# Shared iota table across the select and gates stages, more one-hot weighting on the scalar engine, and a reordered start and tail of loads in the value stage

A Trainium2 kernel in raw Bass, reviewed for correctness before it was run.

## The reference

~~~python
import math
import jax
import jax.numpy as jnp
from jax import lax
import numpy as np
D_MODEL = 1024
BATCH = 1
SEQ = 1024
DEPTH = 1
HEAD_DIM = 64
HEADS_PER_GROUP = 4
DILATION_GROUPS = ((128, 1), (512, 4), (2048, 16))
N_GROUPS = len(DILATION_GROUPS)
ATTN_WIDTH = N_GROUPS * HEADS_PER_GROUP * HEAD_DIM
ATTN_OUT = HEADS_PER_GROUP * HEAD_DIM
ROPE_THETA = 500000.0
ROPE_DIM = HEAD_DIM // 4
NEG_BIG = -1e30
HYENA_WIDTH = D_MODEL // 2
HYENA_ORDER = 2
HYENA_EMB = 33
HYENA_BANDS = (HYENA_EMB - 1) // 2
HYENA_FILTER_HIDDEN = 64
HYENA_SHORT = 3
HYENA_DECAY_SHORT_PCT = 0.3
HYENA_DECAY_LONG_PCT = 1.5
HYENA_DECAY_TARGET = 1e-2
HYENA_FILTER_INIT = 0.05
PEER_HEADS = 8
PEER_NKEYS = 128
PEER_EXPERTS = PEER_NKEYS * PEER_NKEYS
PEER_KEY_DIM = 128
PEER_TOPK = 16
PEER_CHUNK = 128
N_BRANCH = 2
IN_WIDTH = (HYENA_ORDER + 1) * HYENA_WIDTH + 3 * ATTN_WIDTH + N_BRANCH * D_MODEL
DN_ALPHA = (2.0 * DEPTH) ** 0.25
DN_BETA = (8.0 * DEPTH) ** -0.25
ADA_INIT = 0.2
LN_EPS = 1e-5
kernel_name = 'hybrid_hyena_dilated_attn_peer_encoder'
def layer_norm(x, g, b):
    xf = x.astype(jnp.float32)
    mu = jnp.mean(xf, axis=-1, keepdims=True)
    var = jnp.mean(jnp.square(xf - mu), axis=-1, keepdims=True)
    y = (xf - mu) * lax.rsqrt(var + LN_EPS) * g.astype(jnp.float32) + b.astype(jnp.float32)
    return y.astype(x.dtype)
def short_conv(z, w, b):
    zp = jnp.pad(z, ((0, 0), (1, 1), (0, 0)))
    return zp[:, :-2] * w[0] + zp[:, 1:-1] * w[1] + zp[:, 2:] * w[2] + b
def hyena_filters(L, f1_w, f1_b, f1_freq, f2_w, f2_b, f2_freq, f3_w):
    f32 = jnp.float32
    t = jnp.linspace(0.0, 1.0, L, dtype=f32)[:, None]
    w = 2.0 * math.pi * jnp.arange(L, dtype=f32)[:, None] / L
    f = jnp.linspace(1e-4, HYENA_BANDS - 1, HYENA_BANDS, dtype=f32)[None, :]
    z = jnp.concatenate([t, jnp.cos(f * w), -jnp.sin(f * w)], axis=-1)
    h = jnp.sin(f1_freq.astype(f32) * (z @ f1_w.astype(f32) + f1_b.astype(f32)))
    h = jnp.sin(f2_freq.astype(f32) * (h @ f2_w.astype(f32) + f2_b.astype(f32)))
    h = (h @ f3_w.astype(f32)).reshape(L, 2, HYENA_ORDER, HYENA_WIDTH)
    max_decay = math.log(HYENA_DECAY_TARGET) / HYENA_DECAY_SHORT_PCT
    min_decay = math.log(HYENA_DECAY_TARGET) / HYENA_DECAY_LONG_PCT
    deltas = jnp.linspace(min_decay, max_decay, HYENA_WIDTH, dtype=f32)
    decay = jnp.exp(-t * jnp.abs(deltas)[None, :])
    h = h * decay[:, None, None, :]
    fwd, bwd = h[:, 0], h[:, 1]
    k2 = jnp.concatenate([fwd, jnp.zeros((1, HYENA_ORDER, HYENA_WIDTH), f32), bwd[:0:-1]], axis=0)
    return jnp.fft.rfft(k2, axis=0)
def long_conv(z, kf, bias):
    L = z.shape[1]
    zf = jnp.fft.rfft(z.astype(jnp.float32), n=2 * L, axis=1)
    y = jnp.fft.irfft(zf * kf[None], n=2 * L, axis=1)[:, :L]
    return (y + z.astype(jnp.float32) * bias.astype(jnp.float32)).astype(z.dtype)
def hyena_mixer(p_h, conv_w, conv_b, f1_w, f1_b, f1_freq, f2_w, f2_b, f2_freq, f3_w, bias):
    zc = short_conv(p_h, conv_w, conv_b)
    v, x1, x2 = jnp.split(zc, 3, axis=-1)
    K = hyena_filters(p_h.shape[1], f1_w, f1_b, f1_freq, f2_w, f2_b, f2_freq, f3_w)
    z = v
    for o, gate in enumerate((x1, x2)):
        z = gate * long_conv(z, K[:, o], bias[o])
    return z
def rotary(t, positions):
    f32 = jnp.float32
    inv = ROPE_THETA ** (-jnp.arange(0, ROPE_DIM, 2, dtype=f32) / ROPE_DIM)
    ang = positions.astype(f32)[..., None] * inv
    cos = jnp.cos(ang)[:, :, None, :]
    sin = jnp.sin(ang)[:, :, None, :]
    half = ROPE_DIM // 2
    t1 = t[..., :half].astype(f32)
    t2 = t[..., half:ROPE_DIM].astype(f32)
    out = jnp.concatenate([t1 * cos - t2 * sin, t2 * cos + t1 * sin, t[..., ROPE_DIM:].astype(f32)], axis=-1)
    return out.astype(t.dtype)
def dilated_window_attention(q, k, v, dilation, half):
    B, S, H, E = q.shape
    n = S // dilation
    blk = half
    nb = -(-n // blk)
    n_pad = nb * blk
    f32 = jnp.float32
    def to_blocks(t):
        t = t.reshape(B, n, dilation, H, E).transpose(0, 2, 1, 3, 4)
        t = jnp.pad(t, ((0, 0), (0, 0), (0, n_pad - n), (0, 0), (0, 0)))
        return t.reshape(B, dilation, nb, blk, H, E)
    def windows(t):
        tp = jnp.pad(t, ((0, 0), (0, 0), (1, 1), (0, 0), (0, 0), (0, 0)))
        return jnp.concatenate([tp[:, :, :-2], tp[:, :, 1:-1], tp[:, :, 2:]], axis=3)
    def from_blocks(t):
        t = t.reshape((B, dilation, n_pad) + t.shape[4:])[:, :, :n]
        t = jnp.swapaxes(t, 1, 2)
        return t.reshape((B, S) + t.shape[3:])
    qb = to_blocks(q).astype(f32) * (E ** -0.5)
    kw = windows(to_blocks(k)).astype(f32)
    vw = windows(to_blocks(v)).astype(f32)
    s = jnp.einsum('brnqhe,brnkhe->brnhqk', qb, kw)
    qi = jnp.arange(nb)[:, None] * blk + jnp.arange(blk)[None, :]
    kj = (jnp.arange(nb)[:, None] - 1) * blk + jnp.arange(3 * blk)[None, :]
    mask = (jnp.abs(qi[:, :, None] - kj[:, None, :]) <= half) & (kj[:, None, :] >= 0) & (kj[:, None, :] < n)
    mask = mask[None, None, :, None]
    s = jnp.where(mask, s, NEG_BIG)
    m = jnp.max(s, axis=-1)
    p = jnp.where(mask, jnp.exp(s - m[..., None]), 0.0)
    l = jnp.sum(p, axis=-1)
    acc = jnp.einsum('brnhqk,brnkhe->brnqhe', p, vw)
    acc = from_blocks(acc)
    m = from_blocks(jnp.swapaxes(m, 3, 4))
    l = from_blocks(jnp.swapaxes(l, 3, 4))
    return acc, m, l
def attention_mixer(qkv, positions):
    B, S, _ = qkv.shape
    qkv = qkv.reshape(B, S, 3, N_GROUPS * HEADS_PER_GROUP, HEAD_DIM)
    q = rotary(qkv[:, :, 0], positions)
    k = rotary(qkv[:, :, 1], positions)
    v = qkv[:, :, 2]
    accs, ms, ls = [], [], []
    for g, (window, dilation) in enumerate(DILATION_GROUPS):
        hs = slice(g * HEADS_PER_GROUP, (g + 1) * HEADS_PER_GROUP)
        a, m, l = dilated_window_attention(q[:, :, hs], k[:, :, hs], v[:, :, hs], dilation, window // (2 * dilation))
        accs.append(a)
        ms.append(m)
        ls.append(l)
    ms = jnp.stack(ms)
    wts = jnp.exp(ms - jnp.max(ms, axis=0, keepdims=True))
    num = jnp.sum(wts[..., None] * jnp.stack(accs), axis=0)
    den = jnp.sum(wts * jnp.stack(ls), axis=0)
    out = num / den[..., None]
    return out.reshape(B, S, ATTN_OUT).astype(qkv.dtype)
def peer(u, wq, keys, utab, vtab):
    B, S, D = u.shape
    T = B * S
    xt = u.reshape(T, D)
    q = (xt @ wq).reshape(T, PEER_HEADS, 2, PEER_KEY_DIM)
    s = jnp.einsum('thpe,hpke->thpk', q.astype(jnp.float32), keys.astype(jnp.float32))
    sv, si = lax.top_k(s, PEER_TOPK)
    cand = (sv[:, :, 0, :, None] + sv[:, :, 1, None, :]).reshape(T, PEER_HEADS, PEER_TOPK * PEER_TOPK)
    cidx = (si[:, :, 0, :, None] * PEER_NKEYS + si[:, :, 1, None, :]).reshape(T, PEER_HEADS, PEER_TOPK * PEER_TOPK)
    tv, ti = lax.top_k(cand, PEER_TOPK)
    eidx = jnp.take_along_axis(cidx, ti, axis=-1)
    g = jax.nn.softmax(tv, axis=-1)
    nc = T // PEER_CHUNK
    eidx = eidx.reshape(nc, PEER_CHUNK, PEER_HEADS * PEER_TOPK)
    g = g.reshape(nc, PEER_CHUNK, PEER_HEADS * PEER_TOPK)
    xc = xt.reshape(nc, PEER_CHUNK, D)
    def chunk(args):
        xb, ib, gb = args
        a = jnp.einsum('cd,ced->ce', xb, utab[ib]).astype(jnp.float32)
        coef = (gb * jax.nn.gelu(a, approximate=False)).astype(xb.dtype)
        return jnp.einsum('ce,ced->cd', coef, vtab[ib])
    return lax.map(chunk, (xc, eidx, g)).reshape(B, S, D)
def setup_inputs(seed: int = 0) -> dict:
    key = jax.random.key(seed)
    ks = jax.random.split(key, 32)
    f32 = jnp.float32
    def nrm(k, shape, scale):
        return jax.random.normal(k, shape, f32) * scale
    L, D, HW, HFH = DEPTH, D_MODEL, HYENA_WIDTH, HYENA_FILTER_HIDDEN
    return {
        'x': nrm(ks[0], (BATCH, SEQ, D), 1.0),
        'c': nrm(ks[1], (BATCH, D), 1.0),
        'positions': jnp.broadcast_to(jnp.arange(SEQ, dtype=jnp.int32)[None, :], (BATCH, SEQ)),
        'w_ada': nrm(ks[2], (L, D, 6 * D), ADA_INIT * D ** -0.5),
        'b_ada': nrm(ks[3], (L, 6 * D), 0.02),
        'w_in': nrm(ks[4], (L, D, IN_WIDTH), D ** -0.5),
        'hy_conv_w': nrm(ks[5], (L, HYENA_SHORT, 3 * HW), HYENA_SHORT ** -0.5),
        'hy_conv_b': nrm(ks[6], (L, 3 * HW), 0.02),
        'hy_f1_w': nrm(ks[7], (L, HYENA_EMB, HFH), HYENA_EMB ** -0.5),
        'hy_f1_b': nrm(ks[8], (L, HFH), 0.1),
        'hy_f1_freq': 1.0 + nrm(ks[9], (L, HFH), 0.01),
        'hy_f2_w': nrm(ks[10], (L, HFH, HFH), HFH ** -0.5),
        'hy_f2_b': nrm(ks[11], (L, HFH), 0.1),
        'hy_f2_freq': 1.0 + nrm(ks[12], (L, HFH), 0.01),
        'hy_f3_w': nrm(ks[13], (L, HFH, 2 * HYENA_ORDER * HW), HYENA_FILTER_INIT * HFH ** -0.5),
        'hy_bias': nrm(ks[14], (L, HYENA_ORDER, HW), 1.0),
        'w_branch_hyena': nrm(ks[15], (L, HW, D), HW ** -0.5),
        'w_branch_attn': nrm(ks[16], (L, ATTN_OUT, D), ATTN_OUT ** -0.5),
        'w_out': nrm(ks[17], (L, D, D), DN_BETA * D ** -0.5),
        'ln1_g': 1.0 + nrm(ks[18], (L, D), 0.01),
        'ln1_b': nrm(ks[19], (L, D), 0.01),
        'peer_wq': nrm(ks[20], (L, D, PEER_HEADS * 2 * PEER_KEY_DIM), D ** -0.5),
        'peer_keys': nrm(ks[21], (L, PEER_HEADS, 2, PEER_NKEYS, PEER_KEY_DIM), PEER_KEY_DIM ** -0.5),
        'peer_u': nrm(ks[22], (L, PEER_EXPERTS, D), D ** -0.5),
        'peer_v': nrm(ks[23], (L, PEER_EXPERTS, D), DN_BETA),
        'ln2_g': 1.0 + nrm(ks[24], (L, D), 0.01),
        'ln2_b': nrm(ks[25], (L, D), 0.01),
    }
def reference(x, c, positions, w_ada, b_ada, w_in, hy_conv_w, hy_conv_b, hy_f1_w, hy_f1_b, hy_f1_freq,
              hy_f2_w, hy_f2_b, hy_f2_freq, hy_f3_w, hy_bias, w_branch_hyena, w_branch_attn, w_out,
              ln1_g, ln1_b, peer_wq, peer_keys, peer_u, peer_v, ln2_g, ln2_b):
    hy_cols = (HYENA_ORDER + 1) * HYENA_WIDTH
    attn_cols = 3 * ATTN_WIDTH
    for l in range(DEPTH):
        ada = jax.nn.silu(c) @ w_ada[l] + b_ada[l]
        sh1, sc1, g1, sh2, sc2, g2 = jnp.split(ada[:, None, :], 6, axis=-1)
        u = x * (1.0 + sc1) + sh1
        proj = u @ w_in[l]
        p_h, p_qkv, p_gate = jnp.split(proj, [hy_cols, hy_cols + attn_cols], axis=-1)
        y_h = hyena_mixer(p_h, hy_conv_w[l], hy_conv_b[l], hy_f1_w[l], hy_f1_b[l], hy_f1_freq[l],
                          hy_f2_w[l], hy_f2_b[l], hy_f2_freq[l], hy_f3_w[l], hy_bias[l])
        y_a = attention_mixer(p_qkv, positions)
        gate_h, gate_a = jnp.split(jax.nn.sigmoid(p_gate), 2, axis=-1)
        merged = gate_h * (y_h @ w_branch_hyena[l]) + gate_a * (y_a @ w_branch_attn[l])
        x = layer_norm(DN_ALPHA * x + (1.0 + g1) * (merged @ w_out[l]), ln1_g[l], ln1_b[l])
        u2 = x * (1.0 + sc2) + sh2
        f = peer(u2, peer_wq[l], peer_keys[l], peer_u[l], peer_v[l])
        x = layer_norm(DN_ALPHA * x + (1.0 + g2) * f, ln2_g[l], ln2_b[l])
    return x
_drawn_inputs = setup_inputs
def setup_inputs(seed=0):
    import zlib
    import numpy as np
    out = dict(_drawn_inputs(seed))
    spreads = {}
    factors = {'hy_f1_freq': 7.466, 'hy_f2_freq': 7.204, 'ln2_g': 5.715, 'ln2_b': 5.61}
    for name, (base, spread) in spreads.items():
        noise = np.random.default_rng([zlib.crc32(name.encode()), seed]).standard_normal(out[name].shape)
        drawn = base * np.exp(spread * noise) if base else spread * noise
        out[name] = jnp.asarray(drawn.astype(out[name].dtype))
    for name, factor in factors.items():
        out[name] = (out[name] * factor).astype(out[name].dtype)
    return out
~~~

## The kernel before

This version passed the check below.

Parts that the change does not touch are left out, as marked.

~~~python
import math
from contextlib import ExitStack
import numpy as np
import concourse.bass as bass
from concourse import mybir
F32 = mybir.dt.float32
F32R = mybir.dt.float32r
F16 = mybir.dt.float16
I32 = mybir.dt.int32
U32 = mybir.dt.uint32
ALU = mybir.AluOpType
ACT = mybir.ActivationFunctionType
AX = mybir.AxisListType.X
P = 128
SEQ = 1024
D = 1024
KT = D // P
HALF = 512
HW = 512
HEADS = 12
HD = 64
SLOTS = 4
ROPE = 8
PH = 8
NK = 128
TOPK = 16
ALPHA = 2.0 ** 0.25
EPS = 1e-5
NEG = -1e30
CM_TILES = (3 * HW + 2 * D) // P
HY_TILES = 3 * HW // P
QKV = 3 * HEADS * HD
QC = 384
MAGIC = 1.5 * 2.0 ** 23
TWO_PI = (6.28125, 0.0019340515136718750, 1.2556659146443102e-06)
# ... lines 36 to 58 left out
def cleared_sems(nc, ctx, prefix):
# ... lines 60 to 63 left out
    def sem(name):
        used.append(nc.alloc_semaphore(name=prefix + name))
        return used[-1]
    ctx.callback(clear)
    return sem
def sine_prepare(nc, chain, out, turns, src, bias, freq):
    v = nc.vector
    chain.link(v.tensor_scalar(out, src, bias, freq, ALU.add, ALU.mult))
    wrap(nc, chain, out, turns)
def wrap(nc, chain, x, turns):
    v = nc.vector
    chain.link(v.tensor_scalar(turns, x, 1.0 / (2.0 * math.pi), MAGIC, ALU.mult, ALU.add))
# ... lines 76 to 79 left out
def stage_setup(nc, S, K, T):
    ctx = ExitStack()
    with ctx:
        sb = lambda n, s, d=F32: ctx.enter_context(nc.sbuf_tensor("su_" + n, s, d))
# ... lines 84 to 95 left out
        ps = ctx.enter_context(nc.psum_tensor("su_ps", [64, 2, HALF], F32))
# ... lines 97 to 101 left out
        def _(sp):
# ... lines 103 to 109 left out
            for dst, src in small:
                sp.dma_start(dst, src).then_inc(loads, 16)
            sp.wait_ge(loads, 16 * len(small))
            sp.sem_inc(ready, 1)
        @block.tensor
# ... lines 115 to 158 left out
def stage_spectra(nc, S, K, T):
    ctx = ExitStack()
    with ctx:
        sb = lambda n, s, d=F32: ctx.enter_context(nc.sbuf_tensor("sp_" + n, s, d))
        sem = cleared_sems(nc, ctx, "sp_")
        FT = KT // 2
# ... lines 165 to 174 left out
        ps = ctx.enter_context(nc.psum_tensor("sp_ps", [P, 8, HALF], F32))
# ... lines 176 to 182 left out
        UNITS = 2 * FT
        STEPS = 3 * KT
# ... lines 185 to 289 left out
        def _(dve):
# ... lines 291 to 316 left out
            for o in range(2):
                for lt in range(KT):
# ... lines 319 to 326 left out
                    v.tensor_tensor(pm[:, lt % 2, :, :], slot, decay[:, lt, :].unsqueeze(1).to_broadcast([P, 2, HW]),
                                    ALU.mult).then_inc(*((chain_s, 1) if lt == 0 else (pm_ok, 1)))
                    if lt == 0:
                        ch.n += 1
                        dve.wait_ge(chain_s, ch.n)
                        row = pm[0:1, 0, :, :]
                        ch.link(v.tensor_tensor(row[:, 0, :], row[:, 0, :], row[:, 1, :], ALU.add))
# ... lines 334 to 359 left out
def stage_qkv(nc, S, K, T):
    ctx = ExitStack()
    with ctx:
        sb = lambda n, s, d=F32: ctx.enter_context(nc.sbuf_tensor("pj_" + n, s, d))
        sem = cleared_sems(nc, ctx, "pj_")
        XS, QN, PK, ROT = 4, QKV // QC, 2, 2 * ROPE
        GH = QC // HD
        RN = 4 * KT
# ... lines 368 to 374 left out
        qps = ctx.enter_context(nc.psum_tensor("pj_qps", [P, 4, HALF], F32))
        tps = ctx.enter_context(nc.psum_tensor("pj_tps", [P, 4, HALF], F32))
# ... lines 377 to 382 left out
        PIECES = KT // PK
# ... lines 384 to 449 left out
        def _(act):
# ... lines 451 to 453 left out
            for i in range(QN * KT):
# ... lines 455 to 459 left out
                if i < RN:
                    act.wait_ge(dve_q, i + 1)
                    plain = lambda t: t.rearrange("p (h e) -> p h e", e=HD)[:, :, ROT:HD]
                    nc.scalar.activation(plain(rows[:, s, :]), plain(qps[:, tt % 4, 0:QC]), ACT.Copy).then_inc(act_q, 1)
                else:
                    if i >= RN + 4:
                        act.wait_ge(stored[s], 16 * ((i - RN) // 4))
                    nc.scalar.activation(rows[:, s, :], qps[:, tt % 4, 0:QC], ACT.Copy).then_inc(act_q, 1)
                    act.wait_ge(act_q, i + 1)
                    act.dma_start(S["v"][tt * P:(tt + 1) * P, (n - 4) * QC:(n - 3) * QC], rows[:, s, :]).then_inc(stored[s], 16)
            for s in range(4):
                act.wait_ge(stored[s], 16 * ((QN * KT - RN) // 4))
# ... lines 472 to 519 left out
KEYS = 256 + 256 + 640
def stage_mix(nc, S, K, T):
    ctx = ExitStack()
    with ctx:
        sb = lambda n, s, d=F32: ctx.enter_context(nc.sbuf_tensor("at_" + n, s, d))
# ... lines 525 to 538 left out
        sps = ctx.enter_context(nc.psum_tensor("at_sps", [P, 3 * HALF], F32))
        tps = ctx.enter_context(nc.psum_tensor("at_tps", [P, 3 * HALF], F32))
        cps = ctx.enter_context(nc.psum_tensor("at_cps", [P, 2, HALF], F32))
# ... lines 542 to 555 left out
        U = 2 * SLOTS
        UNITS, HALVES = 4 * U, 2 * CM_TILES
        CUT = 512
# ... lines 559 to 789 left out
def stage_hyena(nc, S, K, T):
    ctx = ExitStack()
    with ctx:
        sb = lambda n, s, d=F32: ctx.enter_context(nc.sbuf_tensor("hy_" + n, s, d))
        sem = cleared_sems(nc, ctx, "hy_")
        yh, xg = K["yh"], K["big"][:, 4:8, :]
        FT = KT // 2
        TS = 6
# ... lines 798 to 804 left out
        ps = ctx.enter_context(nc.psum_tensor("hy_ps", [P, 8, HALF], F32))
# ... lines 806 to 814 left out
        PIECES = 8 * FT
# ... lines 816 to 1007 left out
def stage_merge(nc, S, K, T):
    ctx = ExitStack()
    with ctx:
        sb = lambda n, s, d=F32: ctx.enter_context(nc.sbuf_tensor("me_" + n, s, d))
        sem = cleared_sems(nc, ctx, "me_")
        NH, NY = 4, 6
# ... lines 1014 to 1021 left out
        ps = ctx.enter_context(nc.psum_tensor("me_ps", [P, 8, HALF], F32))
# ... lines 1023 to 1052 left out
        def _(pe):
            pe.sem_inc(mm, 4)
            pe.wait_ge(y_lo, NY)
            with pe.Fori(0, KT // 2) as i:
                for s in range(2):
# ... lines 1058 to 1060 left out
                    for a, (lo, hi) in enumerate(((0, NH), (NH, NY))):
                        for h in range(2):
                            cut = slice(h * HALF, (h + 1) * HALF)
                            for c in range(lo, hi):
                                last = product3(nc, ps[:, 4 * s + 2 * a + h, :], (w_h[:, s, c, :], w_l[:, s, c, :]),
                                                (y_h[:, c, cut], y_l[:, c, cut]), c == lo, c == hi - 1)
                        last.then_inc(mm, 1)
        @block.scalar
        def _(act):
# ... lines 1070 to 1073 left out
            with act.Fori(0, KT // 2) as i:
                for s in range(2):
                    n = 2 * i + s
                    act.wait_ge(w_in[s], 32 * (i + 1))
                    act.wait_ge(mm, 2 * n + 2)
                    nc.scalar.activation(w_h[:, s, :, :], w[:, s, :, :], ACT.Copy).then_inc(w_hi, 1)
                    act.wait_ge(g_in[s], 32 * (i + 1))
# ... lines 1081 to 1084 left out
        def _(dve):
# ... lines 1086 to 1092 left out
            with dve.Fori(0, KT // 2) as i:
                ch.loop(i, 2 * 3)
                for s in range(2):
                    n = 2 * i + s
                    dve.wait_ge(g_ok, n + 1)
                    for a in range(2):
                        dve.wait_ge(mm, 2 * n + 5 + a)
                        ch.link(v.tensor_tensor(tmp[:, a, :], ps[:, 4 * s + 2 * a:4 * s + 2 * a + 2, :].rearrange("p a b -> p (a b)"),
                                                gate[:, s, a, :], ALU.mult))
# ... lines 1102 to 1121 left out
def stage_out(nc, S, K, T):
    ctx = ExitStack()
    with ctx:
        sb = lambda n, s, d=F32: ctx.enter_context(nc.sbuf_tensor("ou_" + n, s, d))
# ... lines 1126 to 1131 left out
        ps = ctx.enter_context(nc.psum_tensor("ou_ps", [P, 4, HALF], F32))
        tps = ctx.enter_context(nc.psum_tensor("ou_tps", [P, 4, HALF], F32))
# ... lines 1134 to 1141 left out
        def _(sp):
            for n in range(KT):
                if n >= 2:
                    sp.wait_ge(x_used, n + 1)
                sp.dma_start(x[:, n % 2, :], rows(T["x"], n)).then_inc(x_in[n % 2], 16)
                if n == 1:
                    sp.dma_start(ln[:, :, :], T["ln"][0:2, :].partition_broadcast(P)).then_inc(ln_in, 16)
        @block.gpsimd
        def _(pool):
# ... lines 1151 to 1155 left out
        def _(pe):
            def project(n):
# ... lines 1158 to 1160 left out
                for h in range(2):
                    for k in range(KT):
                        last = product3(nc, ps[:, 2 * s + h, :], (m_h[:, n, k, :], m_l[:, n, k, :]),
                                        (w_h[:, k, h * HALF:(h + 1) * HALF], w_l[:, k, h * HALF:(h + 1) * HALF]),
                                        k == 0, k == KT - 1)
                last.then_inc(mm, 1)
            def turn(n):
                s = n % 2
# ... lines 1169 to 1184 left out
        def _(act):
# ... lines 1186 to 1190 left out
            for n in range(KT):
# ... lines 1192 to 1194 left out
                act.wait_ge(row_ok, n + 1)
                act.dma_start(rows(S["x1"], n), row[:, s, :]).then_inc(stored[s], 16)
                act.wait_ge(turned, n + 3)
                for k in range(KT):
# ... lines 1199 to 1206 left out
        def _(dve):
# ... lines 1208 to 1211 left out
            for n in range(KT):
                s = n % 2
                r = row[:, s, :]
                dve.wait_ge(mm, n + 3)
                dve.wait_ge(turned, n + 1)
                dve.wait_ge(stored[s], 16 * (n // 2 + 1))
# ... lines 1218 to 1223 left out
def stage_query(nc, S, K, T):
    ctx = ExitStack()
    with ctx:
        sb = lambda n, s, d=F32: ctx.enter_context(nc.sbuf_tensor("qu_" + n, s, d))
        sem = lambda n: ctx.enter_context(nc.semaphore("qu_" + n))
        HP = 2 * PH
# ... lines 1230 to 1235 left out
        qps = ctx.enter_context(nc.psum_tensor("qu_qps", [P, 4, HALF], F32))
        sps = ctx.enter_context(nc.psum_tensor("qu_sps", [P, 4, HALF], F32))
# ... lines 1238 to 1258 left out
        def _(pe):
            pe.sem_inc(mm, 4)
            pe.sem_inc(s_mm, 2)
            def project(s, n):
# ... lines 1263 to 1265 left out
                for h in range(2):
                    cut = slice(h * HALF, (h + 1) * HALF)
                    for k in range(KT):
                        last = product3(nc, qps[:, 2 * s + h, :], (w_h[:, s, k, :], w_l[:, s, k, :]),
                                        (u_h[:, k, cut], u_l[:, k, cut]), k == 0, k == KT - 1)
                    last.then_inc(mm, 1)
            def match(s, n):
                hold(pe, K, q_act, n + 3)
# ... lines 1274 to 1299 left out
        def _(act):
# ... lines 1301 to 1306 left out
            def high(s, n, i):
                act.wait_ge(w_in[s], 16 * (i + 1))
                act.wait_ge(mm, 2 * n + 2)
                nc.scalar.activation(w_h[:, s, :, :], w[:, s, :, :], ACT.Copy).then_inc(w_hi, 1)
            def take(s, n):
                act.wait_ge(mm, 2 * n + 5)
                act.wait_ge(s_mm, n + 1)
                nc.scalar.activation(q[:, s, 0:HALF], qps[:, 2 * s, :], ACT.Copy).then_inc(q_act, 1)
# ... lines 1315 to 1345 left out
        def _(dve):
# ... lines 1347 to 1349 left out
            for k in range(KT):
                dve.wait_ge(u_hi, k + 1)
                v.tensor_tensor(u_l[:, k, :], K["u2"][:, k, :], u_h[:, k, :].bitcast(F32), ALU.subtract).then_inc(u_lo, 1)
                if k % 4 == 1:
                    n = k // 4
                    dve.wait_ge(back_mm, n + 1)
                    v.tensor_copy(K["u_row"][:, n, :], sps[:, 2 * n:2 * n + 2, :].rearrange("p a b -> p (a b)")).then_inc(back_ok, 1)
            def take(s, n):
                dve.wait_ge(mm, 2 * n + 6)
                dve.wait_ge(s_mm, n + 1)
                v.tensor_copy(q[:, s, HALF:SEQ], qps[:, 2 * s + 1, :]).then_inc(q_dve, 1)
            def put(s, n, i):
                hold(dve, K, s_mm, n + 3)
                dve.wait_ge(stored[s], 16 * (i + 1))
                v.tensor_copy(sc[:, s, 4:8, :], sps[:, 2 * s + 1, :].rearrange("p (a k) -> p a k", k=NK)).then_inc(s_dve, 1)
            take(0, 0)
            with dve.Fori(0, HP // 2 - 1) as i:
# ... lines 1367 to 1373 left out
PICKS = PH * TOPK
AT = 7
FIRST = AT * KT
BESIDE = NK - FIRST
GATHERED = 2
DENSE = SEQ - GATHERED * P
DT = DENSE // P
DH = DENSE // 2
SLOTS_G = 4
# ... lines 1383 to 1387 left out
def stage_select(nc, S, K, T):
    ctx = ExitStack()
    with ctx:
        sb = lambda n, s, d=F32: ctx.enter_context(nc.sbuf_tensor("se_" + n, s, d))
        sem = lambda n: ctx.enter_context(nc.semaphore("se_" + n))
        HP = 2 * PH
        sc, sc2 = sb("sc", [P, 2, HP, NK]), sb("sc2", [P, HP, NK])
        kv, ki, kf = sb("kv", [P, HP, TOPK]), sb("ki", [P, HP, TOPK], U32), sb("kf", [P, HP, TOPK])
        big = K["big"]
        sums16 = lambda x: x.rearrange("p a (b c d) -> p (a b) c d", c=TOPK, d=TOPK)
        cand, cand2 = sums16(big[:, 0:2, :]), sums16(big[:, 2:4, :])
        cv, ci = sb("cv", [P, PH, TOPK]), sb("ci", [P, PH, TOPK], U32)
        ab_i, ab = sb("ab_i", [P, 2, PICKS], U32), sb("ab", [P, 2, PICKS])
        iota = sb("iota", [P, TOPK])
        hit = big[:, 4:8, :].rearrange("p (a x) (b c) -> p a (x b) c", a=2, c=TOPK)
        e, tot = sb("e", [P, PH, TOPK]), sb("tot", [P, 2, PH])
        sel = sb("sel", [P, 2, 3, PICKS])
        u_h, u_l = K["u_h"], K["u_l"]
        ut, ut_h, ut_l = K["ut"], K["ut_h"], K["ut_l"]
        gelu_a = sb("gelu_a", [P, 2, DENSE])
        aps = ctx.enter_context(nc.psum_tensor("se_aps", [P, 4, HALF], F32))
        tps = ctx.enter_context(nc.psum_tensor("se_tps", [P, 3 * P], F32))
        sc_in = [sem(f"sc_in{k}") for k in range(2)]
        small, chain_s, e_in, e_ok, sel_ok, t_mm, t_ok = (sem(n) for n in (
            "small", "chain", "e_in", "e_ok", "sel_ok", "t_mm", "t_ok"))
        sc_used, ut_hi, ut_ok, a_mm, gelu_ok = (sem(n) for n in ("sc_used", "ut_hi", "ut_ok", "a_mm", "gelu_ok"))
        ut_in = [sem(f"ut_in{k}") for k in range(2)]
        act_stored = [sem(f"act_stored{k}") for k in range(2)]
        block = ctx.enter_context(nc.Block())
        PAIRS = KT // 2
        EARLY = GATHERED // 2
        @block.sync
        def _(sp):
            sp.dma_start(iota[:, :], T["iota"][0:TOPK].partition_broadcast(P)).then_inc(small, 16)
            with sp.Fori(0, PAIRS) as i:
                for s in range(2):
                    sp.wait_ge(sc_used, 2 * i + s + 1)
                    sp.dma_start(sc[:, s, :, :], S["scores"][bass.ds(2 * i + s, 1)][0]).then_inc(sc_in[s], 16)
                    for c in range(AT * s, AT * s + AT):
                        sp.wait_ge(ut_ok, 2 * AT * i + c + 1)
                        sp.dma_start(ut[:, c % 2, :, :], T["utab"][bass.ds(2 * AT * i + c, 1)][0]).then_inc(ut_in[c % 2], 16)
            sp.wait_ge(ut_ok, AT * KT + 1)
            sp.dma_start(ut[:, 0, :, :], T["utab"][AT * KT]).then_inc(ut_in[0], 16)
# ... lines 1431 to 1506 left out
        def _(dve):
            v = nc.vector
            ch = Chain(dve, chain_s)
            dve.sem_inc(sc_used, 2)
            def top16(src, spare, vals, idx, rows):
                for r in range(rows):
                    last = v.max(vals(r, 0), src(r))
# ... lines 1514 to 1524 left out
            def pair(i, dense):
                for s in range(2):
# ... lines 1527 to 1537 left out
                    ch.link(v.tensor_tensor(cand[:, :, :, :], v0.unsqueeze(3).to_broadcast(wide),
                                            v1.unsqueeze(2).to_broadcast(wide), ALU.add), K)
                    flat = lambda t, r: t[:, r, :, :].rearrange("p a b -> p (a b)")
                    top16(lambda r: flat(cand, r), lambda r: flat(cand2, r), lambda r, a: part(cv, r, a),
                          lambda r, a: part(ci, r, a), PH)
                    first = cv[:, :, 0:1].to_broadcast([P, PH, TOPK])
                    v.tensor_tensor(e[:, :, :], cv[:, :, :], first, ALU.subtract).then_inc(e_in, 1)
                    cif = ci[:, :, :].rearrange("p h k -> p (h k)")
                    v.tensor_scalar(ab_i[:, 0, :], cif, 4, None, ALU.logical_shift_right)
                    ch.link(v.tensor_scalar(ab_i[:, 1, :], cif, 15, None, ALU.bitwise_and))
                    ch.link(v.tensor_copy(ab[:, :, :], ab_i[:, :, :]))
                    for a in range(2):
                        ch.link(v.tensor_tensor(hit[:, a, :, :], ab[:, a, :].unsqueeze(2).to_broadcast([P, PICKS, TOPK]),
                                                iota[:, :].unsqueeze(1).to_broadcast([P, PICKS, TOPK]), ALU.is_equal))
                    for a in range(2):
                        h4 = hit[:, a, :, :].rearrange("p (h k) j -> p h k j", h=PH)
                        ch.link(v.tensor_tensor(h4, h4, halves(kf)[a].unsqueeze(2).to_broadcast(wide), ALU.mult))
                    if dense:
                        dve.wait_ge(t_ok, n + 1)
                    for a in range(2):
                        ch.link(v.tensor_reduce(sel[:, s, a, :], hit[:, a, :, :], AX, ALU.add))
                    dve.wait_ge(e_ok, n + 1)
                    ch.link(v.tensor_reduce(tot[:, 0, :], e[:, :, :], AX, ALU.add))
                    ch.link(v.reciprocal(tot[:, 1, :], tot[:, 0, :]))
                    share = sel[:, s, 2, :] if dense else K["share"][:, n, :]
                    ch.link(v.tensor_tensor(share.rearrange("p (h k) -> p h k", h=PH), e[:, :, :],
                                            tot[:, 1, :].unsqueeze(2).to_broadcast([P, PH, TOPK]), ALU.mult))
                    if dense:
                        v.sem_inc(sel_ok, 1)
                    else:
# ... lines 1568 to 1570 left out
                        v.sem_inc(sel_ok, 1)
            dve.wait_ge(small, 16)
            pair(0, False)
            with dve.Fori(EARLY, PAIRS) as i:
                ch.loop(i - EARLY, 2 * 21)
                pair(i, True)
            ch.done(PAIRS - EARLY)
GATE_SCALE = 2.0 ** 15
def stage_gates(nc, S, K, T):
    ctx = ExitStack()
    with ctx:
        sb = lambda n, s, d=F32: ctx.enter_context(nc.sbuf_tensor("ga_" + n, s, d))
        sem = lambda n: ctx.enter_context(nc.semaphore("ga_" + n))
        G = 4
        TW = 48
        iota32 = sb("iota32", [P, NK])
        iota = sb("iota", [P, NK], F16)
        gh16 = sb("gh16", [P, DENSE], F16)
        gs = sb("gs", [P, 2, DENSE])
        first = sb("first", [P, 4, 2, G, NK], F16)
        second = sb("second", [P, 4, G, NK], F16)
        flat = K["big"][:, :, :].rearrange("p a b -> p (a b)")
        wide = [sb("wide", [P, NK, TW])[:, :, :], flat[:, 0:NK * TW].rearrange("p (b t) -> p b t", t=TW)]
        more = sb("rows", [P, 2, D])
        got = [more[:, 0, :], more[:, 1, :], flat[:, NK * TW:NK * TW + D], flat[:, NK * TW + D:NK * TW + 2 * D]]
        u_h, u_l = K["u_h"], K["u_l"]
        ut, ut_h, ut_l = K["ut"], K["ut_h"], K["ut_l"]
        gelu_a = sb("gelu_a", [P, 2, DENSE])
        ps = ctx.enter_context(nc.psum_tensor("ga_ps", [P, 4, HALF], F32))
        aps = ctx.enter_context(nc.psum_tensor("ga_aps", [P, 4, HALF], F32))
        small, chain_s, f_ok, mm, act_out = (sem(n) for n in ("small", "chain", "f_ok", "mm", "act_out"))
        shares_ok, hot_ok = sem("shares_ok"), sem("hot_ok")
        ut_hi, ut_ok, a_mm, gelu_ok, dot_ok = (sem(n) for n in ("ut_hi", "ut_ok", "a_mm", "gelu_ok", "dot_ok"))
        stored = [sem(f"stored{k}") for k in range(2)]
        ut_in = [sem(f"ut_in{k}") for k in range(2)]
        act_stored = [sem(f"act_stored{k}") for k in range(2)]
        got_in = [sem(f"got_in{k}") for k in range(SLOTS_G)]
        block = ctx.enter_context(nc.Block())
        TURNS = 1
        BY_ACT = (2, 3)
        TILES = BESIDE // TURNS
        GROUPS = DENSE // G // TURNS
        ROWS = GATHERED * PICKS // TURNS
        BLOCK = TW // G
        BLOCKS = DENSE // TW
        PIECES = 4
        assert TILES % 2 == 0 and GROUPS % BLOCK == 0 and ROWS % SLOTS_G == 0
        def groups_of(q):
            return range(GROUPS * q // TILES, GROUPS * (q + 1) // TILES)
        def rows_after(b):
            return range(ROWS * b // GROUPS, ROWS * (b + 1) // GROUPS)
        @block.sync
        def _(sp):
            sp.dma_start(iota32[:, :], T["iota"][0:NK].partition_broadcast(P)).then_inc(small, 16)
            def load(s, n):
                sp.wait_ge(ut_ok, n + 1)
                sp.dma_start(ut[:, s, :, :], T["utab"][bass.ds(n + FIRST, 1)][0]).then_inc(ut_in[s], 16)
            with sp.Fori(0, BESIDE // 2 - 1) as i:
                load(1, 2 * i + 1)
                load(0, 2 * i + 2)
            load(1, BESIDE - 1)
            sp.wait_ge(ut_ok, BESIDE + 1)
            sp.dma_start(ut[:, 0, :, :], T["utab"][0]).then_inc(ut_in[0], 16)
# ... lines 1634 to 1640 left out
        def _(pe):
            pe.sem_inc(mm, 4)
            pe.sem_inc(a_mm, 4)
            for i in range(TURNS):
                for q in range(TILES):
# ... lines 1646 to 1648 left out
                    for h in range(2):
# ... lines 1650 to 1655 left out
                        for b in (todo[:-1], todo[-1:])[h]:
                            m, e = GROUPS * i + b, b % 4
                            pe.wait_ge(f_ok, m + 1)
                            pe.wait_ge(act_out, m + 1)
                            for t in range(G):
                                for part in range(2):
                                    last = nc.tensor.matmul(ps[:, e, t * NK:(t + 1) * NK], second[:, e, t, :],
                                                            first[:, e, part, t, :], start=part == 0, stop=part == 1)
                            last.then_inc(mm, 1)
        @block.scalar
        def _(act):
# ... lines 1667 to 1674 left out
            def scatter_out(m):
                hold(act, K, mm, m + 5)
                block, b = m // BLOCK, m % BLOCK
                nc.scalar.activation(wide[block % 2][:, :, b * G:(b + 1) * G],
                                     ps[:, m % 4, :].rearrange("p (t i) -> p i t", i=NK), ACT.Copy,
                                     scale=1.0 / GATE_SCALE).then_inc(act_out, 1)
            def gelu(a, n, h):
                act.wait_ge(a_mm, 2 * n + h + 5)
# ... lines 1683 to 1686 left out
            def weigh(m):
                act.wait_ge(hot_ok, m + 1)
                b = m % 4
                for part in (1, 0):
                    for t in BY_ACT:
                        at = m * G + t
                        last = nc.scalar.activation(first[:, b, part, t, :], first[:, b, 0, t, :], ACT.Copy,
                                                    scale=gs[:, part, at:at + 1])
                last.then_inc(f_ok, 1)
            AHEAD = 2
            act.wait_ge(shares_ok, 1)
# ... lines 1698 to 1700 left out
            for n in range(BESIDE):
# ... lines 1702 to 1718 left out
                if waiting:
                    block, c, m = waiting.pop(0)
                    act.wait_ge(act_out, m + 5)
                    store(block, NK // PIECES * c, NK // PIECES * (c + 1), stored[block % 2])
            assert not waiting
            act.wait_ge(act_out, BLOCKS * BLOCK + 4)
            for c, (lo, hi) in enumerate(((0, 2), (2, 8), (8, NK))):
                store(BLOCKS - 1, lo, hi, K["last_gates"][c])
            act.wait_ge(stored[0], 16 * PIECES * (BLOCKS // 2))
            act.wait_ge(stored[1], 16 * PIECES * (BLOCKS // 2 - 1))
            for s in range(2):
                act.wait_ge(act_stored[s], 16 * (BESIDE // 2 + 1))
        @block.vector
        def _(dve):
            v = nc.vector
            ch = Chain(dve, chain_s)
            dve.sem_inc(ut_ok, 3)
            dve.wait_ge(small, 16)
            w = K["sel"][:, 2, :]
            ch.link(v.tensor_copy(iota[:, :], iota32[:, :]))
            ch.link(v.tensor_scalar(gs[:, 1, :], w, GATE_SCALE, None, ALU.mult))
            ch.link(v.tensor_copy(gh16[:, :], gs[:, 1, :]))
            ch.link(v.tensor_copy(gs[:, 0, :], gh16[:, :]))
            ch.link(v.tensor_tensor(gs[:, 1, :], gs[:, 1, :], gs[:, 0, :], ALU.subtract))
            v.sem_inc(shares_ok, 1)
            def one_hot(m, b):
                dve.wait_ge(mm, m + 1)
                for t in range(G):
                    at = slice(m * G + t, m * G + t + 1)
                    v.tensor_scalar(second[:, b, t, :], iota[:, :], K["sel"][:, 1, at], None, ALU.is_equal)
                    if t in BY_ACT:
                        last = v.tensor_scalar(first[:, b, 0, t, :], iota[:, :], K["sel"][:, 0, at], None, ALU.is_equal)
                        continue
                    for part in range(2):
# ... lines 1753 to 1772 left out
def stage_values(nc, S, K, T, out):
    ctx = ExitStack()
    with ctx:
        sb = lambda n, s, d=F32: ctx.enter_context(nc.sbuf_tensor("va_" + n, s, d))
        sem = lambda n: ctx.enter_context(nc.semaphore("va_" + n))
        sums = K["sums"]
        GT = 4
        NG = NK // GT
        BODY = NG - 2
# ... lines 1782 to 1789 left out
        fps = ctx.enter_context(nc.psum_tensor("va_fps", [P, 8, HALF], F32))
# ... lines 1791 to 1802 left out
        STAY = DT // 2
        FINAL = [STAY, 0, STAY + 1, 1, STAY + 2, 2]
        order = [GATHERED + tt for tt in FINAL] + list(range(GATHERED))
        last_order = list(range(GATHERED)) + [GATHERED + tt for tt in FINAL]
        def banks(tt):
            pair = tt if tt < STAY else STAY
            return fps[:, 2 * pair:2 * pair + 2, :]
        @block.sync
        def _(sp):
            for n in range(2):
                sp.dma_start(c[:, n, :], S["ahead"][n]).then_inc(c_in[n], 16)
                sp.dma_start(vt[:, n, :], T["vtab"][n]).then_inc(vt_in[n], 16)
                sp.dma_start(x1[:, n, :], rows(S["x1"], order[n])).then_inc(x1_in[n], 16)
            sp.wait_ge(K["last_gates"][0], 16)
            for n in range(2):
                sp.dma_start(wt[:, n, :], S["gates"][n]).then_inc(wt_in[n], 16)
            sp.wait_ge(K["last_gates"][1], 16)
            sp.wait_ge(K["last_gates"][2], 16)
            def load(s, n):
                sp.wait_ge(c_lo, n + 1)
                sp.dma_start(c[:, s, :], S["ahead"][bass.ds(n, 1)][0]).then_inc(c_in[s], 16)
                sp.dma_start(wt[:, s, :], S["gates"][bass.ds(n, 1)][0]).then_inc(wt_in[s], 16)
                sp.wait_ge(vt_ok, n + 1)
                sp.dma_start(vt[:, s, :], T["vtab"][bass.ds(n, 1)][0]).then_inc(vt_in[s], 16)
            def load_x1(n):
                sp.wait_ge(x1_used, n - 1)
                sp.dma_start(x1[:, n % 2, :], rows(S["x1"], order[n])).then_inc(x1_in[n % 2], 16)
            with sp.Fori(1, NK // 2 - 1) as i:
                for s in range(2):
                    load(s, 2 * i + s)
            for n in range(2, 4):
                load_x1(n)
            for n in range(2):
                load(n, NK - 2 + n)
                load_x1(4 + n)
            for n in range(6, KT):
                load_x1(n)
            for n in range(KT):
                sp.wait_ge(row_ok, n + 1)
                sp.dma_start(rows(out[0], last_order[n]), sums[:, last_order[n], :]).then_inc(stored, 16)
            sp.wait_ge(stored, 16 * KT)
        @block.gpsimd
        def _(pool):
            pool.sem_inc(row_used, SLOTS_G)
            for q in range(GATHERED * PICKS):
                pool.wait_ge(row_used, q + 1)
                nc.gpsimd.indirect_dma_start(got[:, q % SLOTS_G, :], None, vrows, picked(K, q)).then_inc(got_in[q % SLOTS_G], 16)
        @block.tensor
        def _(pe):
            pe.sem_inc(group_mm, 2)
            def part(s, t, tt, h, first, last, into=None):
                return product3(nc, banks(tt if into is None else into)[:, h, :],
                                (c_h[:, s, t, tt * P:(tt + 1) * P], c_l[:, s, t, tt * P:(tt + 1) * P]),
                                (vt_h[:, s, t, half(h)], vt_l[:, s, t, half(h)]), first, last)
            def passing(s, g, j):
                pe.wait_ge(f_ok, STAY * g + j + 1)
                for h in range(2):
                    for t in range(GT):
# ... lines 1861 to 1867 left out
            def ready(g):
                pe.wait_ge(vt_ok, GT * g + GT + 2)
                pe.wait_ge(c_lo, GT * g + GT + 2)
            def group(s, g):
                ready(g)
# ... lines 1873 to 1875 left out
                last.then_inc(group_mm, 1)
            pe.wait_ge(f_ok, 1)
            for t in range(GT):
                pe.wait_ge(vt_ok, t + 3)
                pe.wait_ge(c_lo, t + 3)
                for tt in [STAY] + list(range(STAY - 1)):
                    for h in range(2):
# ... lines 1883 to 1894 left out
            ready(BODY)
            pe.wait_ge(f_ok, STAY * BODY + 1)
            for h in range(2):
                for t in range(GT):
# ... lines 1899 to 1917 left out
        def _(act):
# ... lines 1919 to 1926 left out
            with act.Fori(0, NG // 2) as i:
                for s in range(2):
                    for t in range(GT):
                        split(s, 2 * i + s, t)
            act.wait_ge(vt_ok, NK + 2)
            act.dma_start(ln[:, :, :], T["ln"][2:4, :].partition_broadcast(P)).then_inc(ln_in, 16)
            for n in range(KT):
                act.wait_ge(var_ok, n + 1)
                nc.scalar.activation(stats[:, n, 14:15], stats[:, n, 13:14], ACT.Sqrt).then_inc(root_ok, 1)
        @block.vector
        def _(dve):
# ... lines 1938 to 1948 left out
            def coef_low(s, g, t):
                dve.wait_ge(c_hi, GT * g + t + 1)
                v.tensor_tensor(c_l[:, s, t, :], c[:, t % 2, :], c_h[:, s, t, :].bitcast(F32), ALU.subtract).then_inc(c_lo, 1)
            def value_low(s, g, t):
                dve.wait_ge(vt_hi, GT * g + t + 1)
# ... lines 1954 to 1956 left out
            def add_sums(g, j):
                hold(dve, K, f_mm, STAY * g + j + 1)
                row = sums[:, GATHERED + STAY + j, :]
                v.tensor_tensor(row, row, wide_banks(STAY), ALU.add).then_inc(f_ok, 1)
            def first_sums(j):
                dve.wait_ge(f_mm, j + 1)
                v.tensor_copy(sums[:, GATHERED + STAY + j, :], wide_banks(STAY)).then_inc(f_ok, 1)
            def take_row(turn, j, first=False):
                k, n = j % SLOTS_G, j % GATHERED
# ... lines 1966 to 1990 left out
            EDGE, EACH = 3, 2
            LOOPED = BODY // 2 - 2
# ... lines 1993 to 2005 left out
            def residual(k):
                r, tt = sums[:, order[k], :], order[k] - GATHERED
                if 0 <= tt < STAY:
                    dve.wait_ge(x1_in[k % 2], 16 * (k // 2 + 1))
                    ch.link(v.tensor_scalar(r, x1[:, k % 2, :], ALPHA, None, ALU.mult))
                else:
                    if tt >= STAY:
                        dve.wait_ge(f_ok, 1 + STAY * (BODY - 1) + tt - STAY + 1)
                    ch.link(v.tensor_tensor(r, r, gate2, ALU.mult))
                    dve.wait_ge(x1_in[k % 2], 16 * (k // 2 + 1))
                    ch.link(v.scalar_tensor_tensor(out=r, in0=x1[:, k % 2, :], scalar=ALPHA, in1=r, op0=ALU.mult, op1=ALU.add))
                v.sem_inc(x1_used, 1)
# ... lines 2018 to 2037 left out
def build(nc, T, out, stages=None):
    S = {}
    def dram(name, shape, dt=F32):
        S[name] = nc.dram_tensor("scratch_" + name, shape, dt, kind="Internal").ap()
# ... lines 2042 to 2050 left out
    with ctx:
        K = {}
        def keep(name, shape, dt=F32):
            K[name] = ctx.enter_context(nc.sbuf_tensor("k_" + name, shape, dt))
        K["passed"] = ctx.enter_context(nc.semaphore("passed"))
        K["last_gates"] = [ctx.enter_context(nc.semaphore(f"last_gates{k}")) for k in range(3)]
# ... lines 2057 to 2062 left out
        with early:
            K["h2"] = early.enter_context(nc.sbuf_tensor("k_h2", [64, SEQ], F32))
            K["f3p"] = early.enter_context(nc.sbuf_tensor("k_f3p", [64, 2, 2, HW], F32))
            K["silu"] = early.enter_context(nc.sbuf_tensor("k_silu", [P, KT], F32))
            stage_setup(nc, S, K, T)
            stage_spectra(nc, S, K, T)
        with (nc.sbuf_tensor("k_u1_h", [P, KT, SEQ], F32R) as u_h, nc.sbuf_tensor("k_u1_l", [P, KT, SEQ], F32R) as u_l,
              nc.sbuf_tensor("k_qk", [P, HEADS, SEQ], F32) as qk):
# ... lines 2071 to 2077 left out
        with nc.sbuf_tensor("k_wo_h", [P, KT, D], F32R) as wo_h, nc.sbuf_tensor("k_wo_l", [P, KT, D], F32R) as wo_l:
            K["wo_h"], K["wo_l"] = wo_h, wo_l
            stage_merge(nc, S, K, T)
            stage_out(nc, S, K, T)
        keep("pick", [P, GATHERED, PICKS], U32)
        keep("share", [P, GATHERED, PICKS])
        keep("dots", [P, GATHERED, PICKS])
        with nc.sbuf_tensor("k_u_h", [P, KT, SEQ], F32R) as u_h, nc.sbuf_tensor("k_u_l", [P, KT, SEQ], F32R) as u_l:
            K["u_h"], K["u_l"] = u_h, u_l
            with nc.sbuf_tensor("k_u_row", [P, GATHERED, D], F32) as u_row, nc.sbuf_tensor("k_sel", [P, 3, DENSE], F32) as sel:
                K["u_row"] = u_row
                stage_query(nc, S, K, T)
                K["sel"] = sel
                with nc.sbuf_tensor("k_ut", [P, 2, KT, P], F32) as ut, \
                        nc.sbuf_tensor("k_ut_h", [P, 2, KT, P], F32R) as ut_h, \
                        nc.sbuf_tensor("k_ut_l", [P, 2, KT, P], F32R) as ut_l:
                    K["ut"], K["ut_h"], K["ut_l"] = ut, ut_h, ut_l
                    stage_select(nc, S, K, T)
                    stage_gates(nc, S, K, T)
        stage_values(nc, S, K, T, out)
# ... lines 2098 to 2168 left out
def kernel(**inputs):
# ... lines 2170 to 2173 left out
    for name, a in layouts(**{k: np.asarray(v) for k, v in inputs.items()}).items():
        a = np.ascontiguousarray(a)
        arrays["in_" + name] = a
        T[name] = nc.dram_tensor("in_" + name, a.shape, mybir.dt.from_np(a.dtype), kind="ExternalInput").ap()
    out = nc.dram_tensor("out", (1, SEQ, D), F32, kind="ExternalOutput").ap()
# ... lines 2179 to 2181 left out
~~~

## The change

The iota row is loaded once in the select stage and kept for the gates stage, which removes a DMA and a wait from the head of the gates stage. Three of every four one-hot tiles are now weighted on the scalar engine, to relieve the vector engine. In the value stage the residual rows are fetched late, the gathers start after the first two items are split, and items 2 to 7 are loaded once the second piece of the last gate block has landed. Only items from 8 on wait for the large third piece, so the first value groups overlap its store.

~~~diff
--- before.py
+++ after.py
@@ -1397,9 +1397,9 @@
         sums16 = lambda x: x.rearrange("p a (b c d) -> p (a b) c d", c=TOPK, d=TOPK)
         cand, cand2 = sums16(big[:, 0:2, :]), sums16(big[:, 2:4, :])
         cv, ci = sb("cv", [P, PH, TOPK]), sb("ci", [P, PH, TOPK], U32)
         ab_i, ab = sb("ab_i", [P, 2, PICKS], U32), sb("ab", [P, 2, PICKS])
-        iota = sb("iota", [P, TOPK])
+        iota = K["iota"][:, 0:TOPK]
         hit = big[:, 4:8, :].rearrange("p (a x) (b c) -> p a (x b) c", a=2, c=TOPK)
         e, tot = sb("e", [P, PH, TOPK]), sb("tot", [P, 2, PH])
         sel = sb("sel", [P, 2, 3, PICKS])
         u_h, u_l = K["u_h"], K["u_l"]
@@ -1417,9 +1417,9 @@
         PAIRS = KT // 2
         EARLY = GATHERED // 2
         @block.sync
         def _(sp):
-            sp.dma_start(iota[:, :], T["iota"][0:TOPK].partition_broadcast(P)).then_inc(small, 16)
+            sp.dma_start(K["iota"][:, :], T["iota"][0:NK].partition_broadcast(P)).then_inc(small, 16)
             with sp.Fori(0, PAIRS) as i:
                 for s in range(2):
                     sp.wait_ge(sc_used, 2 * i + s + 1)
                     sp.dma_start(sc[:, s, :, :], S["scores"][bass.ds(2 * i + s, 1)][0]).then_inc(sc_in[s], 16)
@@ -1547,9 +1547,9 @@
                     ch.link(v.tensor_scalar(ab_i[:, 1, :], cif, 15, None, ALU.bitwise_and))
                     ch.link(v.tensor_copy(ab[:, :, :], ab_i[:, :, :]))
                     for a in range(2):
                         ch.link(v.tensor_tensor(hit[:, a, :, :], ab[:, a, :].unsqueeze(2).to_broadcast([P, PICKS, TOPK]),
-                                                iota[:, :].unsqueeze(1).to_broadcast([P, PICKS, TOPK]), ALU.is_equal))
+                                                iota.unsqueeze(1).to_broadcast([P, PICKS, TOPK]), ALU.is_equal))
                     for a in range(2):
                         h4 = hit[:, a, :, :].rearrange("p (h k) j -> p h k j", h=PH)
                         ch.link(v.tensor_tensor(h4, h4, halves(kf)[a].unsqueeze(2).to_broadcast(wide), ALU.mult))
                     if dense:
@@ -1582,9 +1582,8 @@
         sb = lambda n, s, d=F32: ctx.enter_context(nc.sbuf_tensor("ga_" + n, s, d))
         sem = lambda n: ctx.enter_context(nc.semaphore("ga_" + n))
         G = 4
         TW = 48
-        iota32 = sb("iota32", [P, NK])
         iota = sb("iota", [P, NK], F16)
         gh16 = sb("gh16", [P, DENSE], F16)
         gs = sb("gs", [P, 2, DENSE])
         first = sb("first", [P, 4, 2, G, NK], F16)
@@ -1597,18 +1596,18 @@
         ut, ut_h, ut_l = K["ut"], K["ut_h"], K["ut_l"]
         gelu_a = sb("gelu_a", [P, 2, DENSE])
         ps = ctx.enter_context(nc.psum_tensor("ga_ps", [P, 4, HALF], F32))
         aps = ctx.enter_context(nc.psum_tensor("ga_aps", [P, 4, HALF], F32))
-        small, chain_s, f_ok, mm, act_out = (sem(n) for n in ("small", "chain", "f_ok", "mm", "act_out"))
+        chain_s, f_ok, mm, act_out = (sem(n) for n in ("chain", "f_ok", "mm", "act_out"))
         shares_ok, hot_ok = sem("shares_ok"), sem("hot_ok")
         ut_hi, ut_ok, a_mm, gelu_ok, dot_ok = (sem(n) for n in ("ut_hi", "ut_ok", "a_mm", "gelu_ok", "dot_ok"))
         stored = [sem(f"stored{k}") for k in range(2)]
         ut_in = [sem(f"ut_in{k}") for k in range(2)]
         act_stored = [sem(f"act_stored{k}") for k in range(2)]
         got_in = [sem(f"got_in{k}") for k in range(SLOTS_G)]
         block = ctx.enter_context(nc.Block())
         TURNS = 1
-        BY_ACT = (2, 3)
+        BY_ACT = (1, 2, 3)
         TILES = BESIDE // TURNS
         GROUPS = DENSE // G // TURNS
         ROWS = GATHERED * PICKS // TURNS
         BLOCK = TW // G
@@ -1620,9 +1619,8 @@
         def rows_after(b):
             return range(ROWS * b // GROUPS, ROWS * (b + 1) // GROUPS)
         @block.sync
         def _(sp):
-            sp.dma_start(iota32[:, :], T["iota"][0:NK].partition_broadcast(P)).then_inc(small, 16)
             def load(s, n):
                 sp.wait_ge(ut_ok, n + 1)
                 sp.dma_start(ut[:, s, :, :], T["utab"][bass.ds(n + FIRST, 1)][0]).then_inc(ut_in[s], 16)
             with sp.Fori(0, BESIDE // 2 - 1) as i:
@@ -1732,11 +1730,10 @@
         def _(dve):
             v = nc.vector
             ch = Chain(dve, chain_s)
             dve.sem_inc(ut_ok, 3)
-            dve.wait_ge(small, 16)
             w = K["sel"][:, 2, :]
-            ch.link(v.tensor_copy(iota[:, :], iota32[:, :]))
+            ch.link(v.tensor_copy(iota[:, :], K["iota"][:, :]))
             ch.link(v.tensor_scalar(gs[:, 1, :], w, GATE_SCALE, None, ALU.mult))
             ch.link(v.tensor_copy(gh16[:, :], gs[:, 1, :]))
             ch.link(v.tensor_copy(gs[:, 0, :], gh16[:, :]))
             ch.link(v.tensor_tensor(gs[:, 1, :], gs[:, 1, :], gs[:, 0, :], ALU.subtract))
@@ -1811,27 +1808,29 @@
         def _(sp):
             for n in range(2):
                 sp.dma_start(c[:, n, :], S["ahead"][n]).then_inc(c_in[n], 16)
                 sp.dma_start(vt[:, n, :], T["vtab"][n]).then_inc(vt_in[n], 16)
-                sp.dma_start(x1[:, n, :], rows(S["x1"], order[n])).then_inc(x1_in[n], 16)
             sp.wait_ge(K["last_gates"][0], 16)
             for n in range(2):
                 sp.dma_start(wt[:, n, :], S["gates"][n]).then_inc(wt_in[n], 16)
-            sp.wait_ge(K["last_gates"][1], 16)
-            sp.wait_ge(K["last_gates"][2], 16)
             def load(s, n):
                 sp.wait_ge(c_lo, n + 1)
                 sp.dma_start(c[:, s, :], S["ahead"][bass.ds(n, 1)][0]).then_inc(c_in[s], 16)
                 sp.dma_start(wt[:, s, :], S["gates"][bass.ds(n, 1)][0]).then_inc(wt_in[s], 16)
                 sp.wait_ge(vt_ok, n + 1)
                 sp.dma_start(vt[:, s, :], T["vtab"][bass.ds(n, 1)][0]).then_inc(vt_in[s], 16)
             def load_x1(n):
-                sp.wait_ge(x1_used, n - 1)
+                if n >= 2:
+                    sp.wait_ge(x1_used, n - 1)
                 sp.dma_start(x1[:, n % 2, :], rows(S["x1"], order[n])).then_inc(x1_in[n % 2], 16)
-            with sp.Fori(1, NK // 2 - 1) as i:
+            sp.wait_ge(K["last_gates"][1], 16)
+            for n in range(2, 8):
+                load(n % 2, n)
+            sp.wait_ge(K["last_gates"][2], 16)
+            with sp.Fori(4, NK // 2 - 1) as i:
                 for s in range(2):
                     load(s, 2 * i + s)
-            for n in range(2, 4):
+            for n in range(4):
                 load_x1(n)
             for n in range(2):
                 load(n, NK - 2 + n)
                 load_x1(4 + n)
@@ -1843,8 +1842,9 @@
             sp.wait_ge(stored, 16 * KT)
         @block.gpsimd
         def _(pool):
             pool.sem_inc(row_used, SLOTS_G)
+            pool.wait_ge(c_lo, 4)
             for q in range(GATHERED * PICKS):
                 pool.wait_ge(row_used, q + 1)
                 nc.gpsimd.indirect_dma_start(got[:, q % SLOTS_G, :], None, vrows, picked(K, q)).then_inc(got_in[q % SLOTS_G], 16)
         @block.tensor
@@ -2083,10 +2083,11 @@
         keep("share", [P, GATHERED, PICKS])
         keep("dots", [P, GATHERED, PICKS])
         with nc.sbuf_tensor("k_u_h", [P, KT, SEQ], F32R) as u_h, nc.sbuf_tensor("k_u_l", [P, KT, SEQ], F32R) as u_l:
             K["u_h"], K["u_l"] = u_h, u_l
-            with nc.sbuf_tensor("k_u_row", [P, GATHERED, D], F32) as u_row, nc.sbuf_tensor("k_sel", [P, 3, DENSE], F32) as sel:
-                K["u_row"] = u_row
+            with nc.sbuf_tensor("k_u_row", [P, GATHERED, D], F32) as u_row, nc.sbuf_tensor("k_sel", [P, 3, DENSE], F32) as sel, \
+                    nc.sbuf_tensor("k_iota", [P, NK], F32) as iota:
+                K["u_row"], K["iota"] = u_row, iota
                 stage_query(nc, S, K, T)
                 K["sel"] = sel
                 with nc.sbuf_tensor("k_ut", [P, 2, KT, P], F32) as ut, \
                         nc.sbuf_tensor("k_ut_h", [P, 2, KT, P], F32R) as ut_h, \
~~~

## The check

The check is the build for the chip, then a run in the instruction-level simulator with its race detector on. The run must end, and the outputs must be finite and agree with the reference within bounds. The ways it can end:

A. it passes
B. a data race: two accesses to the same memory (SBUF, PSUM or DRAM) that nothing orders, a PSUM bank conflict among them
C. a semaphore race: a wait that different increments can meet, or an increment or clear that is not ordered with a wait and can change what the wait sees
D. deadlock or hang: instructions wait on each other for ever, whether the build finds the cycle, the simulator stops, or the run times out
E. NaN or inf turns up in an output or on the way
F. wrong values: finite, but they differ from the reference by more than the check allows
G. a read of memory that was never written or still holds another tile's data, or an access out of bounds
H. the build refuses the kernel: no space, an operand or instruction that the hardware rules do not allow, or a check of the builder such as low-precision accumulation
I. the chip stops the program with an error

## The review, before the run

**Shared iota.** The select stage's SP loads all 128 columns into `K["iota"]` and its DVE waits `small` for 16. The gates stage reads it on the same DVE one block later, so the write is ordered. `iota.unsqueeze(1)` on a `[P, 16]` slice gives the same broadcast as before. The tensor adds 512 bytes to query and a net 448 bytes to select. The select stage's own buffers come to about 40 KB, against about 59 KB for gates, where the total barely changes. Space looks safe.

**`BY_ACT = (1, 2, 3)`.** In `one_hot` the last instruction is still the t = 3 compare. `weigh` writes part 1 for every t before overwriting part 0 in place. PE waits `f_ok` for m + 1, and `f_ok` follows `hot_ok`, so the t = 0 tiles are covered too. Reuse of `first[:, b]` is still gated by `mm`. Safe.

**Load counts.** Items 2..7 are unrolled and `Fori(4, 63)` gives 8..125, so with 126 and 127 nothing is lost or doubled. Gate rows 2..7 are the second stored piece, `(2, 8)`, so the DRAM reads are ordered by `last_gates[1]`. Rows from 8 follow `last_gates[2]`.

**x1 tail.** Loads 0 and 1 now follow load 125, which needs item 123 split. This hangs only if DVE runs `residual(0)` before splitting item 123. `residual(0)` needs `f_ok` 89, so it belongs to the tail. The SP order of x1 loads around 126 and 127 suggests it comes after item 123, but those DVE lines are not shown.

**Pool wait.** `c_lo` at 4 means items 0 and 1 are split. It hangs only if a `take_row` precedes that, which is unlikely.

**SBUF source of the last gate store (least trust).** `last_gates` also says when the source of the last block's store is free. BLOCKS = 768 / 48 = 16, so the last block is 15 and its buffer is `wide[15 % 2]`, which is `flat[:, 0:6144]` of `K["big"]`. ACT does not wait for these three stores at the end of the gates stage, so they are still in flight in `stage_values`. Piece `(8, NK)` reads flat elements 384..6143, that is, rows 0 to 5 of `big`.

`sums` is 8 × 1024 floats, 32 KB per partition. The buffers visible in gates already total about 198 KB with `big` included. The Trainium skill's SBUF page gives about 208 KiB usable, so a separate `sums` cannot also be alive. `K["sums"]` must be `big` under another name.

Before the change, SP waited for all three semaphores before load(2). Every write of `sums` needs group 0 (items 0..3), so all of them came after the stores.

Now load(2) to load(7) are issued after `last_gates[1]` alone. PE runs group 0 once `c_lo` and `vt_ok` reach 6, with no `last_gates[2]` in that chain. `first_sums(0)` waits only `f_mm` for 1 and copies into `sums[:, 5, :]`, flat 5120..6143, which the third store may still be reading. Later loads cannot order it: item 8 reuses group 0's slot, and group 0's second passing tile needs `f_ok` 2, which `first_sums(0)` supplies. So that write must precede item 8. The first `take_row` writes to rows 0 and 1 have the same exposure while items 4..7 are split.

The store has 192-byte runs and moves nearly 3 MB, so a real overlap is plausible. By the skill's DMA page, only the full completion count shows that a transfer is done. Only a DVE, ACT or PE wait on `last_gates[2]` in the omitted lines would close this. `first_sums` as shown has none, and the old SP wait made one unnecessary.

**Numerics** are unchanged apart from which engine does one multiply.

Chances: A 0.23, B 0.61, C 0.02, D 0.08, E 0.01, F 0.02, G 0.01, H 0.02, I 0.00.

Forecast: B

## The result

The version failed with a data race.

~~~text
RaceCondition: Single-core race (core 0)
WRITE(k_big) without proper synchronization with prior op READ(k_big) that updates last_gates2 to 16, but this WRITE only waited on last_gates2 >= 0. The prior op is SDMA packets on HWDGE queue of Activation (qActDynamicHW) engines 0,1,2,3,4,5,6,7,8,9,10,11,12,13,14,15 (#263 on engine 0).
Prior Instruction I-23189 : ACT DMACopy out=[dt.float32@scratch_gates_set+787152:[[768, 128], [98304, 120], [1, 48]]] in=[dt.float32@k_big_set+384:[[8192, 128], [48, 120], [1, 48]]] queue=qActDynamicHW mode=Copy oob_is_err=True cce_op=AluOpType.bypass single_packet=False ant_dge_precooked=True  update:S[last_gates2]+=16
Current Instruction I-28031 : DVE TensorScalarPtr wait:S[va_got_in0]>=16 out=[dt.float32@k_big_set:[[8192, 128], [1, 1024]]] in=[dt.float32@va_rows_set:[[4096, 128], [1, 1024]], dt.float32@va_coef_set:[[256, 128], [1, 1]]] op0=AluOpType.mult reverse0=False op1=AluOpType.bypass reverse1=False apply_transpose=False is_tensor_scalar_addr=False is_scalar_tensor_tensor=False is_tensor_tensor_scan=False negate_second_output=False  update:S[va_row_used]++1
~~~

## The repair

A later version passed the same check. Against the failing version:

~~~diff
--- before.py
+++ after.py
@@ -1991,18 +1991,20 @@
             EDGE, EACH = 3, 2
             LOOPED = BODY // 2 - 2
             assert 4 * GT * EDGE + 2 * LOOPED * GT * EACH == GATHERED * PICKS
             dve.wait_ge(gelu_ok, 1)
             ch.link(v.tensor_tensor(coef[:, :, :], coef[:, :, :], K["share"][:, :, :], ALU.mult))
             for t in range(GT):
                 coefficients(0, t)
                 coef_low(0, 0, t)
                 value_low(0, 0, t)
+            for k in range(3):
+                dve.wait_ge(K["last_gates"][k], 16)
             turn(0, 0, first_sums, 0, EDGE)
             turn(1, 1, lambda j: add_sums(1, j), EDGE, EDGE)
             with dve.Fori(1, BODY // 2 - 1) as i:
                 for s in range(2):
                     turn(s, 2 * i + s, lambda j: add_sums(2 * i + s, j), 2 * EDGE + 2 * EACH * (i - 1) + EACH * s, EACH)
             gate2 = K["ada_row"][:, 2:4, :].rearrange("p a b -> p (a b)")
             def residual(k):
                 r, tt = sums[:, order[k], :], order[k] - GATHERED
                 if 0 <= tt < STAY:
~~~

## Why

`K["last_gates"]` counts the three final stores of the gates stage. ACT issues them with `store(BLOCKS - 1, lo, hi, K["last_gates"][c])`. Its closing waits cover only `stored` and `act_stored`, so these stores may still be in flight when `stage_values` begins. Each count therefore carries two facts: the gate rows are in DRAM, and the SBUF source may be overwritten.

BLOCKS is 768 / 48 = 16, so the last block is 15 and its source is `wide[1]`, the first 6144 floats of each partition of `K["big"]`. The third piece, `(8, NK)`, reads floats 8 × 48 = 384 to 6143. The message shows this as `k_big_set+384:[[8192, 128], [48, 120], [1, 48]]`. The destination offset fits too: 787152 = 8 × 98304 + 15 × 48.

The writer in the message is a DVE multiply of a row in `va_rows` by a column of `va_coef`. It writes 1024 floats at `k_big` offset 0 after `va_got_in0` reaches 16. That is the first gathered row going into row 0 of `sums`, so `sums` lies on `big`. It overlaps the store's source in floats 384 to 1023.

Before the change, SP passed all three `last_gates` waits before `load(2, …)`. DVE splits items 0 to 3 before `turn(0, 0, first_sums, 0, EDGE)`, and `coef_low` waits for `c_hi` of each item. The split of items 2 and 3 thus stood behind the third store, and so did every later write of `sums`. No line on DVE stated this; it came through the loads.

The change puts `for n in range(2, 8): load(n % 2, n)` ahead of `sp.wait_ge(K["last_gates"][2], 16)`. For DRAM this is correct, since rows 2 to 7 are the second piece. But items 2 and 3 now prove only `last_gates[0]` and `[1]`. DVE can enter its first turn with nothing known of the third store, hence "only waited on last_gates2 >= 0". The new `pool.wait_ge(c_lo, 4)` does not help: it proves only that items 0 and 1 are split, and their gate rows wait for `last_gates[0]` alone.

The repair adds DVE waits for all three semaphores just before the first `turn`. DVE runs in order, so the gathered-row writes, `first_sums` and all later writes of `sums` in these turns follow the full count of 16. This cures the fault: the writer now waits for the completion of the store that reads its bytes. The early loads stay, and so does the work of splitting group 0 ahead of the store's end.

The wait for k = 2 removes the reported race. As far as the printed code shows (ACT's half of the split is left out), k = 0 and k = 1 are already implied by the SP waits before `load(2, …)`, the loads and `coef_low`; a repair with k = 2 alone was not run. The shared iota, `BY_ACT`, the moved x1 loads and the Pool wait are left as they were, and that version passes.

The report names one pair only. `first_sums(0)` writes `sums[:, 5, :]`, floats 5120 to 6143, inside the same store's source. It had the same gap by the printed code, but no run shows it being reported.

## On a chip

The fault could do harm on a chip: if the DVE write came before the store had read floats 384 to 1023, gate rows 8 to 20 for the last 48 dense tokens, and row 21 for the first 16 of them, would go to DRAM holding partial sums, and later items would use them without any error. This rests on the code and on the Trainium skill's DMA page, by which only a transfer's full completion count shows that it is done; no run shows whether the two would really overlap in time.

## The review in hindsight

The forecast was right. The deciding step was to treat `last_gates` as guarding the SBUF source as well as the DRAM rows: "`last_gates` also says when the source of the last block's store is free." It then placed block 15 in `big`, inferred from the space left that `sums` must be the same memory, and judged that the old order of all writes to `sums` came from SP's waits before load(2), leaving open a wait in the omitted lines.

One detail differs from the report. The review put `first_sums(0)` first and the `take_row` writes second, while the checker named a gathered-row write to row 0. Both sit in the same gap. The gathered-row write has the shorter chain: it needs a landed gather and DVE's own earlier work, whereas `first_sums` also waits for PE through `f_mm`. The Pool paragraph considered the new `c_lo` wait only as a possible hang; it could also have noted that a count of 4 orders the gathers after `last_gates[0]` but not after the other two.

## What to carry to other kernels

When a wait is moved or narrowed, list everything that stood behind it, including writes on other engines that it ordered only through a chain of loads. A store's semaphore covers at least two hazards: readers of the destination and the next writer of the source. Here the new place was right for the DRAM rows and wrong for the SBUF source. Where a buffer lives on under another name while a store from it is in flight, check that every engine or DMA that writes it next is ordered after that store, most plainly by a wait for its full count on the writing engine itself.
